# A change to a kernel

A Trainium2 kernel in Tile for eight cores. Each change is traced through the code before it is run; then its result is given, and at the end why.

## The inputs

From the reference program:

~~~python
D_MODEL = 1024
BATCH = 1
SEQ = 512
DEPTH = 2
N_MIXERS = 2
N_SSD_LAYERS = (DEPTH + 1) // 2
N_DSA_LAYERS = DEPTH // 2
EPS = 1e-6
SSD_EXPAND = 2
SSD_D_INNER = SSD_EXPAND * D_MODEL
SSD_HEAD_DIM = 64
SSD_HEADS = SSD_D_INNER // SSD_HEAD_DIM
SSD_GROUPS = 8
SSD_HEADS_PER_GROUP = SSD_HEADS // SSD_GROUPS
SSD_STATE = 128
SSD_CONV = 4
SSD_CHUNK = 128
SSD_GN = SSD_GROUPS * SSD_STATE
SSD_CONV_DIM = SSD_D_INNER + 2 * SSD_GN
SSD_PROJ = SSD_D_INNER + SSD_CONV_DIM + SSD_HEADS
ATT_HEADS = 16
ATT_KV_HEADS = 4
ATT_Q_PER_KV = ATT_HEADS // ATT_KV_HEADS
ATT_HEAD_DIM = 64
IDX_HEADS = 8
IDX_HEAD_DIM = 64
TOPK_MAX = 256
Q_BLOCK = 128
DSA_Q_END = ATT_HEADS * ATT_HEAD_DIM
DSA_K_END = DSA_Q_END + ATT_KV_HEADS * ATT_HEAD_DIM
DSA_V_END = DSA_K_END + ATT_KV_HEADS * ATT_HEAD_DIM
DSA_QI_END = DSA_V_END + IDX_HEADS * IDX_HEAD_DIM
DSA_KI_END = DSA_QI_END + IDX_HEAD_DIM
DSA_PROJ = DSA_KI_END + IDX_HEADS
MOE_GROUPS = 4
MOE_EXPERTS_PER_GROUP = 4
MOE_TOPK = 2
~~~

The reference program's inputs, by name, type and shape, before any split over the cores:

~~~text
x: bfloat16 [1, 512, 1024]
c: bfloat16 [1, 1024]
ada_w: bfloat16 [2, 1024, 6144]
ada_b: bfloat16 [2, 6144]
norm_mix: bfloat16 [2, 1024]
norm_ffn: bfloat16 [2, 1024]
ssd_w_in: bfloat16 [1, 1024, 6176]
ssd_conv_w: bfloat16 [1, 4, 4096]
ssd_conv_b: bfloat16 [1, 4096]
ssd_dt_bias: bfloat16 [1, 32]
ssd_a_log: bfloat16 [1, 32]
ssd_d: bfloat16 [1, 32]
ssd_norm: bfloat16 [1, 2048]
ssd_w_out: bfloat16 [1, 2048, 1024]
dsa_w_in: bfloat16 [1, 1024, 2120]
dsa_q_norm: bfloat16 [1, 64]
dsa_k_norm: bfloat16 [1, 64]
dsa_w_out: bfloat16 [1, 1024, 1024]
moe_w_group: bfloat16 [2, 1024, 4]
moe_b_group: bfloat16 [2, 4]
moe_w_expert: bfloat16 [2, 1024, 16]
moe_b_expert: bfloat16 [2, 16]
moe_w1: bfloat16 [2, 16, 1024, 256]
moe_w3: bfloat16 [2, 16, 1024, 256]
moe_w2: bfloat16 [2, 16, 256, 1024]
~~~

## The kernel

This version passes the check below. Parts that the changes do not touch are left out, as marked.

~~~python
import concourse.bass as bass
from concourse import mybir
from concourse.masks import make_identity
F32 = mybir.dt.float32
BF = mybir.dt.bfloat16
F16 = mybir.dt.float16
FR = mybir.dt.float32r
I32 = mybir.dt.int32
AF = mybir.ActivationFunctionType
ALU = mybir.AluOpType
AX = mybir.AxisListType
ET = mybir.EngineType
G8 = [list(range(8))]
EPS = 1e-6
NEG = -1e30
def input_shard_spec():
    e8 = ("core_a", "core_b", "hbm")
    return {
        "ada_w": (None, None, e8),
        "ada_b": (None, e8),
        "moe_w1": (None, e8, None, None),
        "moe_w3": (None, e8, None, None),
        "moe_w2": (None, e8, None, None),
    }
def kernel(tc, ins, outs):
    nc = tc.nc
    V, S, PE, GP, SY = nc.vector, nc.scalar, nc.tensor, nc.gpsimd, nc.sync
    out = outs[0]
    pid = nc.partition_id()
    def mm(o, l, r, start, stop, **kw):
        PE.matmul(o, l, r, start=start, stop=stop, **kw)
    def bc(cc, d, s, p, q):
        kind, p = p
        return cc.remote_dma_broadcast_einops(d, s, remote_sem=cc.sems[q], sizes={"a": 16} if "(c a)" in p else None, **{kind: p})
    def gather(dst, src, pat):
        with tc.collective(replica_groups=G8, shared_outs=[d for d in dst], sems=1) as cc:
            tot = 0
            for d, s, p in zip(dst, src, pat):
                tot += bc(cc, d, s, p, 0)
            cc.wait_inc(cc.sems[0], tot, acquire=[d for d in dst])
    from contextlib import ExitStack
    with ExitStack() as es:
        cst = es.enter_context(tc.sbuf_pool(name="cst", bufs=1))
        ps = es.enter_context(tc.psum_pool(name="ps", bufs=8))
        def bank(shape, dt=F32):
            return ps.tile(shape, dt, name="bank", tag="bank")
        identf = cst.tile([128, 128], F32, name="identf")
        identb = cst.tile([128, 128], BF, name="identb")
        make_identity(nc, identb[:])
        io = cst.tile([128, 624], I32, name="io")
        GP.iota(io[:], pattern=[[1, 624]], base=-112, channel_multiplier=0)
        pc = cst.tile([128, 1], I32, name="pc")
        GP.iota(pc[:], pattern=[[0, 1]], base=0, channel_multiplier=1)
        make_identity(nc, identf[:])
        epsc = cst.tile([128, 1], F32, name="epsc")
        V.memset(epsc[:], EPS)
        ones = cst.tile([128, 128], F32, name="ones")
        V.memset(ones[:], 1.0)
        blk = cst.tile([128, 128], F32, name="blk")
        V.memset(blk[:], 0.0)
        V.memset(blk[0:64, 0:64], 1.0)
        V.memset(blk[64:128, 64:128], 1.0)
        onek = cst.tile([1, 128], BF, name="onek")
        V.memset(onek[:], 1.0)
        oner = cst.tile([1, 64], BF, name="oner")
        V.memset(oner[:], 1.0)
        sel = cst.tile([4, 512], F32, name="sel")
        GP.memset(sel[:], 1.0)
        GP.affine_select(out=sel[:], in_=sel[:], pattern=[[1, 512]], compare_op=ALU.is_ge, fill=0.0, base=0, channel_multiplier=-128)
        GP.affine_select(out=sel[:], in_=sel[:], pattern=[[-1, 512]], compare_op=ALU.is_ge, fill=0.0, base=127, channel_multiplier=128)
        ntri = cst.tile([128, 4, 128], BF, name="ntri")
        GP.memset(ntri[:], 0.0)
        GP.affine_select(out=ntri[:], in_=ntri[:], pattern=[[0, 4], [1, 128]], compare_op=ALU.is_ge, fill=NEG, base=0, channel_multiplier=-1)
        dsel = cst.tile([128, 128], F32, name="dsel")
        V.tensor_add(dsel[:, 0:64], identf[:, 0:64], identf[:, 64:128])
        V.tensor_copy(dsel[:, 64:128], dsel[:, 0:64])
        maskb = cst.tile([128, 512], F32, name="maskb")
        x0T = cst.tile([128, 8, 64], F32, name="x0T")
        x1T = cst.tile([128, 8, 64], F32, name="x1T")
        modA = [cst.tile([128, 8, 6], F32, name=f"modA{i}") for i in range(2)]
        vT = cst.tile([128, 52], F32, name="vT")
        aM = [cst.tile([128, 8], F32, name=f"aM{i}") for i in range(4)]
        wr = [cst.tile([128, 8, 20], BF, name=f"wr{i}") for i in range(2)]
        br = [cst.tile([1, 20], BF, name=f"br{i}") for i in range(2)]
        qn = cst.tile([128, 2], F32, name="qn")
        hsq = cst.tile([128, 8, 64], F32, name="hsq")
        xa = cst.tile([128, 8, 64], F32, name="xa")
        aS = cst.tile([128, 8, 64], F32, name="aS")
        sr = cst.tile([128, 4, 64], F32, name="sr")
        hx = cst.tile([128, 2, 8, 64], F16, name="hx")
        rbias = [cst.tile([64, 20], F32, name=f"rbias{n}") for n in range(2)]
        scol = cst.tile([64, 4], F32, name="scol")
        wb = [cst.tile([128, 8], F32, name=f"wb{n}") for n in range(2)]
        shb = [cst.tile([128, 8, 2], BF, name=f"shb{n}") for n in range(3)]
        selc = cst.tile([2, 256], FR, name="selc")
        dum = cst.tile([128, 1], F32, name="dum")
        wp = es.enter_context(tc.sbuf_pool(name="wp", bufs=1))
        w1 = wp.tile([128, 2, 8, 256], BF, name="w1")
        w3 = wp.tile([128, 2, 8, 256], BF, name="w3")
        w2 = wp.tile([128, 2, 2, 1024], BF, name="w2")
        def load_w13(i, e):
            SY.dma_start(out=w1[:, e], in_=ins["moe_w1"][i, e].rearrange("(k p) f -> p k f", p=128))
            SY.dma_start(out=w3[:, e], in_=ins["moe_w3"][i, e].rearrange("(k p) f -> p k f", p=128))
        def load_w2(i):
            for e in range(2):
                SY.dma_start(out=w2[:, e], in_=ins["moe_w2"][i, e].rearrange("(f p) d -> p f d", p=128))
        def mod(i, j):
            return modA[i][:].rearrange("p r j -> p (r j)")[:, 8 * j:8 * j + 8]
        def rsqrt(y, v, n):
            S.activation(y, v, AF.Sqrt, bias=epsc[0:y.shape[0], :], scale=1.0 / n)
            V.reciprocal(y, y)
        pAg = tc.sbuf_pool(name="pA", bufs=1)
        pA = pAg.__enter__()
        t = lambda shape, dt, name, **k: pA.tile(shape, dt, name=name, **k)
        vrow = t([52, 128], BF, "vrow")
        x_sb = t([128, 4, 1024], BF, "x_sb", tag="xsb")
        xv = ins["x"][0].rearrange("(c p) d -> p c d", p=128)
        S.activation(dum[:], epsc[:], AF.Silu)
        S.dma_start(out=vrow[0:8, :], in_=ins["c"][0].rearrange("(k p) -> k p", p=128))
        for h in range(2):
            SY.dma_start(out=x_sb[:, 2 * h:2 * h + 2], in_=xv[:, 2 * h:2 * h + 2])
        adaw = [cst.tile([128, 8, 768], BF, name=f"adaw{i}", tag="adaw") for i in range(2)]
        S.dma_start(out=vrow[40:52, :], in_=ins["ada_b"].rearrange("i (j p) -> (i j) p", p=128))
        S.dma_start(out=vrow[8:24, :], in_=ins["norm_mix"].rearrange("i (k p) -> (i k) p", p=128))
        S.dma_start(out=vrow[24:40, :], in_=ins["norm_ffn"].rearrange("i (k p) -> (i k) p", p=128))
        wib = t([128, 8, 772], BF, "wib", tag="wout")
        win = ins["ssd_w_in"][0].rearrange("(k p) n -> p k n", p=128)
        def load_ada(i):
            for h in range(4):
                SY.dma_start(out=adaw[i][:, 2 * h:2 * h + 2], in_=ins["ada_w"][i].rearrange("(k p) n -> p k n", p=128)[:, 2 * h:2 * h + 2])
        load_ada(0)
        def load_bc(h):
            k = slice(4 * h, 4 * h + 4)
            SY.dma_start(out=wib[:, k, 512:640], in_=win[:, k, bass.ds(pid * 128 + 4096, 128)])
            SY.dma_start(out=wib[:, k, 640:768], in_=win[:, k, bass.ds(pid * 128 + 5120, 128)])
        SY.dma_start(out=wib[:, :, 768:772], in_=win[:, :, bass.ds(pid * 4 + 6144, 4)])
        load_bc(0)
        crow = t([20, 128], BF, "crow")
        nrow = t([1, 256], BF, "nrow")
        def load_conv():
            cw, cbs = ins["ssd_conv_w"][0], ins["ssd_conv_b"]
            SY.dma_start(out=crow[0:4, :], in_=cw[:, bass.ds(pid * 256, 128)])
            SY.dma_start(out=crow[4:8, :], in_=cw[:, bass.ds(pid * 256 + 128, 128)])
            SY.dma_start(out=crow[8:12, :], in_=cw[:, bass.ds(pid * 128 + 2048, 128)])
            SY.dma_start(out=crow[12:16, :], in_=cw[:, bass.ds(pid * 128 + 3072, 128)])
            SY.dma_start(out=crow[16:18, :], in_=cbs[0, bass.ds(pid * 256, 256)].rearrange("(b p) -> b p", p=128))
            SY.dma_start(out=crow[18:19, :], in_=cbs[0:1, bass.ds(pid * 128 + 2048, 128)])
            SY.dma_start(out=crow[19:20, :], in_=cbs[0:1, bass.ds(pid * 128 + 3072, 128)])
            SY.dma_start(out=nrow[:], in_=ins["ssd_norm"][0:1, bass.ds(pid * 256, 256)])
        load_conv()
        h4 = t([4, 3], BF, "h4")
        for q, nm in enumerate(["ssd_dt_bias", "ssd_a_log", "ssd_d"]):
            SY.dma_start(out=h4[:, q:q + 1], in_=ins[nm][0, bass.ds(pid * 4, 4)].rearrange("(t c) -> t c", c=1))
        mloc = [cst.tile([128, 6], F32, name=f"mloc{i}") for i in range(2)]
        wi = cst.tile([128, 8, 772], FR, name="wi", tag="wi")
        xo = t([64, 1024], BF, "xo")
        def load_rest():
            V.tensor_copy(wib[0:1, 0, 0:2], mloc[0][0:1, 0:2])
            V.tensor_copy(wib[0:1, 0, 256:258], mloc[0][0:1, 0:2])
            for c0 in (512, 640):
                V.tensor_copy(wib[0:1, 4, c0:c0 + 2], mloc[0][0:1, 0:2])
            load_bc(1)
            SY.dma_start(out=wib[:, :, 256:512], in_=win[:, :, bass.ds(pid * 256 + 2048, 256)])
            SY.dma_start(out=wib[:, :, 0:256], in_=win[:, :, bass.ds(pid * 256, 256)])
            for c in range(4):
                SY.dma_start(out=xo[16 * c:16 * c + 16, :], in_=ins["x"][0, bass.ds(pid * 16 + 128 * c, 16), :])
            load_ada(1)
            for i in range(2):
                SY.dma_start(out=wr[i][:, :, 0:4], in_=ins["moe_w_group"][i].rearrange("(k p) n -> p k n", p=128))
                SY.dma_start(out=wr[i][:, :, 4:20], in_=ins["moe_w_expert"][i].rearrange("(k p) n -> p k n", p=128))
                SY.dma_start(out=br[i][:, 0:4], in_=ins["moe_b_group"][i:i + 1, :])
                SY.dma_start(out=br[i][:, 4:20], in_=ins["moe_b_expert"][i:i + 1, :])
            for b in range(2):
                SY.dma_start(out=qnb[64 * b:64 * b + 64, 0:1], in_=ins["dsa_q_norm"][0].rearrange("(t c) -> t c", c=1))
                SY.dma_start(out=qnb[64 * b:64 * b + 64, 1:2], in_=ins["dsa_k_norm"][0].rearrange("(t c) -> t c", c=1))
        qnb = cst.tile([128, 2], BF, name="qnb")
        def warm(n, l, r):
            p = bank([128, 512])
            for _ in range(n):
                mm(p[0:l.shape[1], 0:r.shape[1]], l, r, True, True)
        msg = tc.manual_schedule(engines={ET.PE, ET.DVE, ET.Activation, ET.Pool, ET.SP})
        msg.__enter__()
        tp = bank([128, 512], BF)
        ss = t([128, 4], F32, "ss")
        rs = t([128, 4], F32, "rs")
        junks = t([128, 2, 1024], BF, "junks", tag="Xd")
        cond = t([128, 8], F32, "cond")
        chl = t([128, 8, 2], BF, "chl")
        def xstat(c):
            junk = junks[:, c % 2]
            if c % 2:
                V.tensor_tensor_reduce(junk, x_sb[:, c, :], x_sb[:, c, :], 1.0, 0.0, ALU.mult, ALU.add, ss[:, c:c + 1])
            else:
                S.activation(junk, x_sb[:, c, :], AF.Square, accum_out=ss[:, c:c + 1])
        xstat(0)
        xstat(1)
        PE.transpose(tp[:, 0:8], vrow[0:8, :], identb[0:8, 0:8])
        S.activation(cond[:], tp[:, 0:8], AF.Silu)
        S.activation(dum[:], epsc[:], AF.Sqrt)
# ... lines 200 to 203 left out
        rsqrt(rs[:], ss[:], 1024)
        dg = t([128, 4, 128], F32, "dg", tag="prev")
        for c in range(4):
            V.tensor_scalar(dg[:, c], identf[:], rs[:, c:c + 1], None, ALU.mult)
        S.activation(dum[:], epsc[:], AF.Exp)
        tps = [bank([128, 2, 512], BF) for k in range(4)]
        for c in range(4):
            for k in range(8):
                PE.transpose(tps[k // 2][:, k % 2, 128 * c:128 * c + 128], x_sb[:, c, 128 * k:128 * k + 128], identb[:])
        rbp = bank([128, 512])
        def ada_mm(i, h, p):
            for j in range(6):
                for k in range(2 * h, 2 * h + 2):
                    mm(p[:, j, h, :], adaw[i][:, k, 128 * j:128 * j + 128], chl[:, k, :], k % 2 == 0, k % 2 == 1)
        def ada_send(i, p):
            V.tensor_reduce(mloc[i][:], p[:].rearrange("p j h q -> p j (h q)"), axis=AX.X, op=ALU.add)
            V.tensor_add(mloc[i][:], mloc[i][:], vT[:, 40 + 6 * i:46 + 6 * i])
            gather([modA[i][:]], [mloc[i][:]], [("repeat", "R p f -> S p R f")])
        def ada_fin(i):
            V.scalar_tensor_tensor(aM[2 * i][:], mod(i, 1), 1.0, vT[:, 8 + 8 * i:16 + 8 * i], ALU.add, ALU.mult)
            V.scalar_tensor_tensor(aM[2 * i + 1][:], mod(i, 4), 1.0, vT[:, 24 + 8 * i:32 + 8 * i], ALU.add, ALU.mult)
        tp = bank([128, 512], BF)
        PE.transpose(tp[:, 0:52], vrow[:], identb[0:52, 0:52])
        warm(1, identb[:], x_sb[:, 3, 0:512])
        for c in range(4):
            mm(rbp[:, 128 * c:128 * c + 128], ones[:], dg[:, c], True, True)
        rb = t([128, 512], F32, "rb", tag="BT")
        V.tensor_copy(rb[:], rbp[:])
        V.tensor_copy(vT[:], tp[:, 0:52])
        pad = bank([128, 6, 4, 2])
        ada_mm(0, 0, pad)
        ada_mm(0, 1, pad)
        ada_mm(0, 2, pad)
        ada_mm(0, 3, pad)
        hh = cst.tile([128, 8, 512], FR, name="hh", tag="hh")
        xr = [t([128, 4, 512], F32, f"xr{q}", tag=f"xr{q}") for q in range(2)]
        def xmul(k):
            V.tensor_mul(xr[k // 2][:, 2 * (k % 2):2 * (k % 2) + 2, :], tps[k][:], rb[:].unsqueeze(1).to_broadcast([128, 2, 512]))
        def hmul(k, eng):
            if eng is V:
                V.tensor_scalar(hh[:, k, :], xr[k // 4][:, k % 4, :], aM[0][:, k:k + 1], mod(0, 0)[:, k:k + 1], ALU.mult, ALU.add)
            else:
                S.activation(hh[:, k, :], xr[k // 4][:, k % 4, :], AF.Identity, bias=mod(0, 0)[:, k:k + 1], scale=aM[0][:, k:k + 1])
        ada_send(0, pad)
        GP.tensor_copy(wi[:, :, 768:772], wib[:, :, 768:772])
        GP.tensor_copy(wi[:, 0:4, 512:640], wib[:, 0:4, 512:640])
        GP.tensor_copy(wi[:, 0:4, 640:768], wib[:, 0:4, 640:768])
        load_rest()
        wout = t([128, 16, 1024], BF, "wout", tag="wout")
        warm(6, identb[:], x_sb[:, 3, 0:512])
        xmul(0)
        ada_fin(0)
        hmul(0, S)
        h4f = t([4, 3], F32, "h4f")
        V.tensor_copy(h4f[:], h4[:])
        hmul(1, S)
        xmul(1)
        hmul(2, S)
        nA = t([4, 1], F32, "nA")
        S.activation(nA[:], h4f[:, 1:2], AF.Exp)
        S.activation(dum[0:4, :], h4f[:, 0:1], AF.Softplus)
        hmul(3, V)
# ... lines 266 to 268 left out
        dd4 = t([4, 4], F32, "dd4")
        V.tensor_scalar(dd4[:], identf[0:4, 0:4], h4f[:, 2:3], None, ALU.mult)
        xmul(3)
        hmul(6, V)
# ... lines 273 to 278 left out
        for q in range(4):
            SY.dma_start(out=wout[:, 4 * q:4 * q + 4], in_=ins["ssd_w_out"][0].rearrange("(k p) n -> p k n", p=128)[:, 4 * q:4 * q + 4])
        load_w13(0, 0)
        def split_sh(n, i, j):
            V.tensor_copy(shb[n][:, :, 0], mod(i, j))
            V.tensor_sub(shb[n][:, :, 1], mod(i, j), shb[n][:, :, 0])
        def router_bias(i):
            p = bank([64, 64])
            for k in range(8):
                mm(p[0:2, 0:20], shb[2 * i][:, k, :], wr[i][:, k, :], k == 0, k == 7)
            row = cst.tile([2, 20], F32, name="row")
            V.tensor_copy(row[:], p[0:2, 0:20])
            p2 = bank([64, 20])
            mm(p2[:], ones[0:2, 0:64], row[:], True, False)
            mm(p2[:], oner[:], br[i][:], False, True)
            V.tensor_copy(rbias[i][:], p2[:])
        def scale_col():
            p = bank([64, 1])
            mm(p[:], sr[0:1, 1], ones[0:1, 0:1], True, True)
            V.tensor_copy(scol[:, 0:1], p[:])
        def shift_bias(i, e):
            wbp = bank([128, 4, 2])
            for f in range(2):
                for q, w in enumerate((w1, w3)):
                    for k in range(8):
                        mm(wbp[:, 2 * f + q, :], w[:, e, k, 128 * f:128 * f + 128], shb[2 * i][:, k, :], k == 0, k == 7)
            V.tensor_reduce(wb[i][:, 4 * e:4 * e + 4], wbp[:], axis=AX.X, op=ALU.add)
        tpc = bank([128, 512], BF)
        dk = bank([128, 512])
        tcp = dk[:, 8:56].rearrange("p (a c j) -> p a c j", a=3, c=4)
        def projs(cols, hook=None):
            out = [bank([128, 512]) for _ in cols]
            for k in range(8):
                for p, (c0, w) in zip(out, cols):
                    mm(p[0:w, :], wi[:, k, c0:c0 + w], hh[:, k, :], k == 0, k == 7)
                if hook and k == 3:
                    hook()
            return out
        def small():
            PE.transpose(tpc[:, 0:20], crow[:], identb[0:20, 0:20])
            mm(dk[:, 256:512], onek[:], nrow[:], True, True)
            mm(dk[:, 0:4], ones[0:4, :], dd4[:], True, True)
        pdt, pB_, pC_ = projs([(768, 4), (512, 128), (640, 128)], small)
        cT = t([128, 20], F32, "cT")
        V.tensor_copy(cT[:], tpc[:, 0:20])
        selr = t([36, 512], FR, "selr")
        Ahl = t([36, 512], FR, "Ahl")
        for z in (selr, Ahl):
            V.tensor_scalar(z[0:36, :], x_sb[0:36, 0, 0:512], 0.0, None, ALU.mult)
        V.tensor_copy(selr[0:4, :], sel[:])
        V.tensor_copy(selr[32:36, :], sel[:])
        zer = t([128, 4], F32, "zer")
        V.memset(zer[:], 0.0)
        us = [t([128, 516], FR, f"u{q}") for q in range(4)]
        for u in us:
            V.tensor_copy(u[:, 0:3], zer[:, 0:3])
        dgc = t([128, 16, 128], FR, "dgc", tag="xsb")
        def taps(tt):
            for j in range(4):
                V.tensor_scalar(dgc[:, 4 * tt + j, :], identf[:], cT[:, 4 * tt + j:4 * tt + j + 1], None, ALU.mult)
        taps(2)
        taps(3)
        (px0,) = projs([(256, 128)])
        (px1,) = projs([(384, 128)])
        dtT = t([4, 512], F32, "dtT")
        S.activation(dtT[:], pdt[0:4, :], AF.Softplus, bias=h4f[:, 0:1])
        dA = t([4, 512], F32, "dA")
        V.tensor_scalar(dA[:], dtT[:], nA[:, 0:1], -1.0, ALU.mult, ALU.mult)
        S.copy(us[2][:, 3:515], pB_[:])
        S.copy(us[3][:, 3:515], pC_[:])
        S.activation(dum[0:4, :], h4f[:, 0:1], AF.Exp)
        S.copy(us[0][:, 3:515], px0[:])
        Acs = t([4, 512], F32, "Acs")
        for c in range(4):
            V.tensor_tensor_scan(Acs[:, 128 * c:128 * c + 128], ones[0:4, :], dA[:, 128 * c:128 * c + 128], 0.0, ALU.mult, ALU.add)
        V.tensor_copy(Ahl[0:4, :], Acs[:])
        Re = t([4, 4, 4], F32, "Re")
        V.tensor_mul(Re[:], identf[0:4, 0:4].unsqueeze(1).to_broadcast([4, 4, 4]), Acs[:, 127:512:128].unsqueeze(2).to_broadcast([4, 4, 4]))
        V.tensor_sub(Ahl[32:36, :], Acs[:], Ahl[0:4, :])
        taps(0)
        for c in range(4):
            PE.transpose(tcp[:, 0, c, :], dtT[:, 128 * c:128 * c + 128], identf[0:4, 0:4])
            PE.transpose(tcp[:, 1, c, :], Acs[:, 128 * c:128 * c + 128], identf[0:4, 0:4])
        mm(dk[:, 40:56], ones[0:4, :], Re[:].rearrange("p c j -> p (c j)"), True, True)
        cols = t([128, 4, 4], F32, "cols")
        ncol = t([128, 4, 4], F32, "ncol")
        ce = t([128, 3, 4, 4], F32, "ce")
        V.tensor_scalar(ncol[:], tcp[:, 1], -1.0, None, ALU.mult)
        V.tensor_copy(cols[:], tcp[:, 0])
        V.tensor_copy(ce[:, 0], tcp[:, 2])
        V.tensor_add(ce[:, 1], ce[:, 0], ncol[:])
        V.tensor_copy(ce[:, 2], tcp[:, 1])
        chd, decE, eA = ce[:, 0], ce[:, 1], ce[:, 2]
        V.tensor_copy(us[1][:, 3:515], px1[:])
        taps(1)
        Dm = t([128, 4, 4, 128], F32, "Dm", tag="xr1")
        dp = [None] * 4
        def dsum(j):
            dp[j] = bank([128, 512])
            mm(dp[j][:], selr[:, 128 * j:128 * j + 128], Ahl[:], True, False)
            mm(dp[j][:], identb[:], ntri[:].rearrange("p c l -> p (c l)"), False, True)
        def decay(j):
            for c in range(4):
                S.activation(Dm[:, c, j, :], dp[j][:, 128 * c:128 * c + 128], AF.Exp, bias=ncol[:, c, j:j + 1])
        def conv(tt, u):
            p = bank([128, 512])
            for j in range(4):
                mm(p[:], dgc[:, 4 * tt + j, :], u[:, j:j + 512], j == 0, j == 3)
            return p
        for j in range(4):
            dsum(j)
        pv = [None] * 4
        S.activation(ce[:], ce[:], AF.Exp)
        for j in range(4):
            decay(j)
        pv[2] = conv(2, us[2])
        pv[3] = conv(3, us[3])
        def zproj(p, c):
            for k in range(8):
                mm(p[:, c % 2, :], hh[:, k, 128 * c:128 * c + 128], wi[:, k, 0:256], k == 0, k == 7)
        zp = [bank([128, 2, 256])]
        zproj(zp[0], 0)
        pv[0] = conv(0, us[0])
        pv[1] = conv(1, us[1])
        zproj(zp[0], 1)
        dtE = t([128, 3, 4], F32, "dtE")
        V.tensor_mul(dtE[:], cols[:, 0:3], decE[:, 0:3])
        V.tensor_scalar(sr[:, 0].rearrange("p (c a) -> p c a", c=4), rb[:].rearrange("p (c t) -> p c t", c=4)[:, :, bass.ds(pid * 16, 16)], 1.0, None, ALU.min)
        V.reciprocal(sr[:, 1], sr[:, 0])
        V.tensor_copy(selc[:], sel[0:2, 0:256])
        GP.tensor_mul(aS[:], aM[1][:].unsqueeze(2).to_broadcast([128, 8, 64]), sr[:, 0].unsqueeze(1).to_broadcast([128, 8, 64]))
        nwb = t([128, 256], F32, "nwb", tag="dA")
        V.tensor_copy(nwb[:], dk[:, 256:512])
        dskip = t([128, 4], F32, "dskip")
        V.tensor_copy(dskip[:], dk[:, 0:4])
        split_sh(0, 0, 3)
        iof = t([128, 1024], F32, "iof", tag="Xe")
        V.tensor_copy(iof[:, 0:624], io[:])
        pf = t([128, 4], F32, "pf")
        V.tensor_copy(pf[:, 0:1], pc[:])
        V.tensor_scalar(pf[:, 1:2], pf[:, 0:1], 64.0, -64.0, ALU.is_ge, ALU.mult)
        V.tensor_add(pf[:, 0:1], pf[:, 0:1], pf[:, 1:2])
        V.tensor_copy(pf[:, 2:3], pf[:, 0:1])
        for m in range(1, 4):
            V.tensor_scalar(pf[:, 1:2], pf[:, 0:1], 16.0 * m, 112.0, ALU.is_ge, ALU.mult)
            V.tensor_add(pf[:, 2:3], pf[:, 2:3], pf[:, 1:2])
        V.tensor_scalar(iof[:, 0:624], iof[:, 0:624], pf[:, 2:3], NEG, ALU.is_gt, ALU.mult)
        V.tensor_copy(maskb[:], iof[:, bass.ds(112 - pid * 16, 512)])
        BT = t([128, 512], F32, "BT", tag="BT")
        CT = t([128, 512], F32, "CT")
        xs = t([128, 2, 512], F32, "xs")
        szt = t([128, 4, 256], F32, "szt")
        S.activation(dum[0:4, :], h4f[:, 0:1], AF.Silu)
        for tt, o in ((2, BT[:]), (3, CT[:]), (0, xs[:, 0, :]), (1, xs[:, 1, :])):
            S.activation(o, pv[tt][:], AF.Silu, bias=cT[:, 16 + tt:17 + tt])
        def zsilu(p, cp):
            S.activation(szt[:, 2 * cp:2 * cp + 2, :], p[:], AF.Silu)
        bp = bank([128, 4, 128])
        for c in range(4):
            PE.transpose(bp[:, c, :], BT[:, 128 * c:128 * c + 128], identf[:])
        cb = bank([128, 4, 128])
        for c in range(4):
            mm(cb[:, c, :], BT[:, 128 * c:128 * c + 128], CT[:, 128 * c:128 * c + 128], True, True)
        Bt = t([128, 4, 128], F32, "Bt", tag="u0")
        V.tensor_copy(Bt[:], bp[:])
        cbs = t([128, 4, 128], F32, "cbs", tag="u1")
        xp = [bank([128, 2, 4, 64]) for _ in range(2)]
        for c in range(4):
            for q in range(2):
                PE.transpose(xp[c // 2][:, c % 2, 2 * q:2 * q + 2, :].rearrange("p j d -> p (j d)"), xs[:, q, 128 * c:128 * c + 128], identf[:])
        S.copy(cbs[:], cb[:])
        zsilu(zp[0], 0)
        def dmul(j):
            if j < 2:
                V.tensor_mul(Dm[:, :, j, :], Dm[:, :, j, :], cb[:])
            else:
                GP.tensor_mul(Dm[:, :, j, :], Dm[:, :, j, :], cbs[:])
        Xd = t([128, 4, 4, 64], F32, "Xd", tag="Xd")
        Xe = t([128, 4, 4, 64], F32, "Xe", tag="Xe")
        XD = t([128, 8, 4, 64], F32, "XD", tag="xr0")
        dmul(2)
        dmul(3)
        dmul(0)
        for c0, n in ((0, 2), (2, 1)):
            V.tensor_mul(Xe[:, c0:c0 + n], xp[c0 // 2][:, 0:n], dtE[:, c0:c0 + n, :].unsqueeze(3).to_broadcast([128, n, 4, 64]))
        def xdt(cp):
            r = slice(2 * cp, 2 * cp + 2)
            V.tensor_mul(Xd[:, r], xp[cp][:], cols[:, r, :].unsqueeze(3).to_broadcast([128, 2, 4, 64]))
        for cp in range(2):
            for j in range(4):
                S.activation(XD[:, 2 * cp:2 * cp + 2, j, :], xp[cp][:, :, j, :], AF.Copy, scale=dskip[:, j:j + 1])
        zp.append(bank([128, 2, 256]))
        zproj(zp[1], 2)
        prev = t([128, 4, 4, 64], F32, "prev", tag="prev")
        y2 = t([128, 4, 256], F32, "y2", tag="xsb")
        yb = [None] * 4
        spv = [None] * 3
        def states(c):
            if c != 1:
                spv[c] = bank([128, 2, 4, 64])
            else:
                spv[1] = spv[0]
            mm(spv[c][:, c % 2].rearrange("p j d -> p (j d)"), Bt[:, c, :], Xe[:, c].rearrange("p j d -> p (j d)"), True, True)
        def carry(c):
            if c == 0:
                V.tensor_copy(prev[:, 1], spv[0][:, 0])
            else:
                for j in range(4):
                    V.scalar_tensor_tensor(prev[:, c + 1, j], prev[:, c, j], chd[:, c, j:j + 1], spv[c][:, c % 2, j], ALU.mult, ALU.add)
        def ydiag(c):
            yb[c] = yb[c] or bank([128, 2, 256])
            for j in range(4):
                mm(yb[c][:, 0, 64 * j:64 * j + 64], Dm[:, c, j, :], Xd[:, c, j, :], True, True)
        def yoff(c):
            yb[c] = bank([128, 2, 256])
            mm(yb[c][:, 1, :], CT[:, 128 * c:128 * c + 128], prev[:, c].rearrange("p j d -> p (j d)"), True, True)
        def yscale(c):
            o = XD[:, 4 + c]
            for j in range(4):
                S.activation(o[:, j, :], yb[c][:, 1, 64 * j:64 * j + 64], AF.Copy, scale=eA[:, c, j:j + 1])
            GP.tensor_add(XD[:, c], XD[:, c], o)
        yTb = [None] * 2
        ysend = [t([128, 8, 2, 2, 32], BF, f"ysend{f}", tag=f"u{2 + f}") for f in range(2)]
        def yA(c):
            V.tensor_add(y2[:, c], yb[c][:, 0, :], XD[:, c].rearrange("p j d -> p (j d)"))
            V.tensor_mul(y2[:, c], y2[:, c], szt[:, c])
        def ySq(c):
            S.activation(szt[:, c], y2[:, c], AF.Square, accum_out=ss[:, c:c + 1])
            S.activation(rs[:, c:c + 1], ss[:, c:c + 1], AF.Sqrt, bias=epsc[:], scale=1.0 / 256)
        def yB(c):
            V.reciprocal(rs[:, c:c + 1], rs[:, c:c + 1])
            V.scalar_tensor_tensor(y2[:, c], y2[:, c], rs[:, c:c + 1], nwb[:], ALU.mult, ALU.mult)
            if c % 2 == 0:
                yTb[c // 2] = bank([128, 2, 2, 128])
            for q in range(2):
                PE.transpose(yTb[c // 2][:, c % 2, q, :], y2[:, c, 128 * q:128 * q + 128], identf[:])
        def yC(f):
            yq = yTb[f][:].rearrange("p c q (s a) -> p q s c a", s=8)
            o = ysend[f][:].rearrange("p s q h (c a) -> p q h s c a", c=2)
            for q in range(2):
                S.copy(o[:, q, 0], yq[:, q])
            for q in range(2):
                V.tensor_sub(o[:, q, 1], yq[:, q], o[:, q, 0])
        xdt(0)
        for c in range(3):
            states(c)
        carry(0)
        xdt(1)
        dmul(1)
        zproj(zp[1], 3)
        zsilu(zp[1], 1)
        S.activation(dum[:], szt[:, 3, 0:1], AF.Sqrt, scale=0.0)
        carry(1)
        carry(2)
        ydiag(0)
        yoff(1)
        ydiag(1)
        yoff(2)
        yoff(3)
        ydiag(2)
        ydiag(3)
        tp = bank([128, 512], BF)
        for k in range(8):
            PE.transpose(tp[:, 64 * k:64 * k + 64], xo[:, 128 * k:128 * k + 128], identb[0:64, 0:64])
        yA(0)
        yscale(1)
        ySq(0)
        yA(1)
        yB(0)
        yscale(2)
        ySq(1)
        yscale(3)
        yA(2)
        yB(1)
        ySq(2)
        yA(3)
        yC(0)
        ySq(3)
        yB(2)
        yB(3)
        yC(1)
        S.copy(x0T[:].rearrange("p k t -> p (k t)"), tp[:])
        pad = bank([128, 6, 4, 2])
        for h in range(4):
            ada_mm(1, h, pad)
        router_bias(0)
        scale_col()
        shift_bias(0, 0)
        warm(6, identb[:], wout[:, 0, 0:512])
        yrecv = t([128, 2, 8, 2, 2, 32], BF, "yrecv", tag="Xe")
        with tc.collective(replica_groups=G8, shared_outs=[yrecv[:, f] for f in range(2)], sems=2) as cc:
            inc = [bc(cc, yrecv[:, f].rearrange("p r t h i -> p r (t h i)"), ysend[f][:].rearrange("p s t h i -> p s (t h i)"), ("rearrange", "R p S f -> S p R f"), f) for f in range(2)]
            for f in range(2):
                cc.wait_inc(cc.sems[f], inc[f], acquire=[yrecv[:, f]])
        wq = cst.tile([128, 8, 1536], BF, name="wq", tag="wi")
        wix = cst.tile([128, 8, 584], BF, name="wix", tag="adaw")
        wdin = ins["dsa_w_in"][0].rearrange("(k p) n -> p k n", p=128)
        def gate(dst, src):
            V.tensor_copy(dst, src)
        def load_q(q):
            SY.dma_start(out=wq[:, :, 512 * q:512 * q + 512], in_=wdin[:, :, 512 * q:512 * q + 512])
# ... lines 580 to 587 left out
        SY.dma_start(out=wix[:], in_=wdin[:, :, 1536:2120])
        load_q(2)
        def load_dsa(src):
            gate(wq[0:1, 0, 0:2], src)
            gate(wq[0:1, 0, 512:514], src)
            load_q(0)
            load_q(1)
        def load_wo(src):
            wo = cst.tile([128, 8, 1024], BF, name="wo", tag="hh")
            gate(wo[0:1, :, 0], src)
            for b in range(2):
                SY.dma_start(out=wo[:, 4 * b:4 * b + 4], in_=ins["dsa_w_out"][0].rearrange("(k p) n -> p k n", p=128)[:, 4 * b:4 * b + 4])
            return wo
        def resid(pc, po, x, g, xo_):
            sl = slice(2 * pc, 2 * pc + 2)
            for dd in range(2):
                d = 2 * pc + dd
                V.scalar_tensor_tensor(xo_[:, d, :], po[:, dd, :], g[:, d:d + 1], x[:, d, :], ALU.mult, ALU.add)
            V.tensor_mul(hx[:, 0, sl], xo_[:, sl], aS[:, sl])
            S.activation(hsq[:, sl], xo_[:, sl], AF.Square)
        def stat_mm(d, p, c=None, start=False, stop=False):
            mm(p[:], ones[:], hsq[:, d], start, stop)
            if c is not None:
                mm(c[:], hsq[:, d], ones[:, 0:1], start, stop)
        def norm(p):
            S.activation(sr[:, 2], p[:], AF.Sqrt, bias=epsc[:], scale=1.0 / 1024)
            V.reciprocal(sr[:, 2], sr[:, 2])
            V.tensor_mul(sr[:, 3], sr[:, 2], sr[:, 1])
        def scale_next(n):
            V.tensor_scalar(sr[:, 0], sr[:, 2], 1.0, None, ALU.min)
            V.reciprocal(sr[:, 1], sr[:, 0])
            GP.tensor_mul(aS[:], aM[n][:].unsqueeze(2).to_broadcast([128, 8, 64]), sr[:, 0].unsqueeze(1).to_broadcast([128, 8, 64]))
        def router(i, rp, pc):
            for k in (2 * pc, 2 * pc + 1):
                for q in range(2):
                    mm(rp[:], hx[:, q, k, :], wr[i][:, k, :], k == 0 and q == 0, k == 7 and q == 1)
        def proj_out(i, hall, hst, mms, x, g, xo_):
            col = bank([64, 1])
            rp = bank([64, 20])
            with tc.collective(replica_groups=G8, shared_outs=hall, sems=4) as cc:
                inc = []
                for pc in range(4):
# ... lines 630 to 633 left out
                    resid(pc, po, x, g, xo_)
                    sl = slice(2 * pc, 2 * pc + 2)
                    inc.append(bc(cc, hall[pc].rearrange("p r k t -> p r (k t)"), hx[:, 0, sl].rearrange("p k t -> p (k t)"), ("repeat", "R p f -> S p R f"), pc))
                    GP.tensor_mul(xa[:, sl], xo_[:, sl], aS[:, sl])
# ... lines 638 to 640 left out
                for pc in range(4):
                    cc.wait_inc(cc.sems[pc], inc[pc], acquire=[hall[pc]])
            S.activation(dum[:], hsq[:, 7, 0:1], AF.Sqrt, scale=0.0)
            stat_mm(0, hst, col, start=True)
            stat_mm(1, hst, col)
            return col, rp
        ada_send(1, pad)
        hst = bank([128, 64])
        hall = cst.tile([128, 4, 8, 2, 64], F16, name="hallA", tag="hh")
        hall = [hall[:, pc] for pc in range(4)]
        def ssd_out(pc, po):
            for dd in range(2):
                d = 2 * pc + dd
                for k in range(16):
                    for q in range(2):
                        mm(po[:, dd, :], wout[:, k, 128 * d:128 * d + 128], yrecv[:, :, k // 2, k % 2, q, :], k == 0 and q == 0, k == 15 and q == 1)
# ... lines 657 to 663 left out
        t2 = lambda shape, dt, name, **k: pB.tile(shape, dt, name=name, **k)
        def make_h(sh, hl):
            for f in range(2):
                s = slice(4 * f, 4 * f + 4)
                b = sh[:, s].unsqueeze(2).to_broadcast([128, 4, 64])
                V.tensor_mul(xa[:, s], xa[:, s], sr[:, 3].unsqueeze(1).to_broadcast([128, 4, 64]))
                V.tensor_add(hl[:, 0, s, :], xa[:, s], b)
            for f in range(2):
                s = slice(4 * f, 4 * f + 4)
                b = sh[:, s].unsqueeze(2).to_broadcast([128, 4, 64])
                (GP if f else V).tensor_add(xa[:, s], xa[:, s], b)
                (GP if f else V).tensor_sub(hl[:, 1, s, :], xa[:, s], hl[:, 0, s, :])
        PIECES = [[0, 1], [2, 3], [4, 5], [6], [7]]
        EF = [(0, 0), (0, 1), (1, 0), (1, 1)]
# ... lines 678 to 681 left out
            def hidden(n, part):
                e, f = EF[n]
                for q, k in part:
                    mm(pp[n][q][:], (w1, w3)[q][:, e, k, 128 * f:128 * f + 128], hall[k // 2][:, :, k % 2, :], k == 0, k == 7)
            def post1(n):
                t1 = t2([128, 512], F32, "s", tag="s", bufs=4)
                V.tensor_mul(t1[:], pp[n][0][:], rbc[:])
                S.activation(t1[:], t1[:], AF.Silu, bias=wb[i][:, 2 * n:2 * n + 1])
                t1s.append(t1)
            def post3(n):
                V.tensor_mul(t3[:, n], pp[n][1][:], rbc[:])
            def fin(m):
                em, fm = EF[m]
                (V if m % 2 else GP).tensor_mul(t1s[m][:], t1s[m][:], cb[em][:])
                V.scalar_tensor_tensor(hid[:, em, fm, :], t3[:, m], wb[i][:, 2 * m + 1:2 * m + 2], t1s[m][:], ALU.add, ALU.mult)
# ... lines 697 to 802 left out
        def attention_bias():
            kqb = bank([128, 5, 2])
            for b in range(2):
                for k in range(8):
                    mm(kqb[64 * b:64 * b + 64, 0, :], wix[:, k, 512:576], shb[1][:, k, :], k == 0, k == 7)
            for q4 in range(4):
                for k in range(8):
                    mm(kqb[:, 1 + q4, :], wix[:, k, 128 * q4:128 * q4 + 128], shb[1][:, k, :], k == 0, k == 7)
            V.tensor_reduce(bkq[:], kqb[:], axis=AX.X, op=ALU.add)
        def late0(cr):
            load_dsa(cr[0:1, 0, 0:2])
            scale_next(2)
# ... lines 815 to 856 left out
        def pj(o, cols_ap):
            for k in range(8):
                for q in range(2):
                    mm(o, cols_ap(k), hl[:, q, k, :], k == 0 and q == 0, k == 7 and q == 1)
# ... lines 861 to 943 left out
        L = t2([128, 128], F32, "L")
# ... lines 945 to 973 left out
        on = t2([128, 8, 64], BF, "on")
# ... lines 975 to 986 left out
        def att_out(pc, po):
            for dd in range(2):
                d = 2 * pc + dd
                for k in range(8):
                    mm(po[:, dd, :], wo[:, k, 128 * d:128 * d + 128], oT[:, k, :], k == 0, k == 7)
# ... lines 992 to 1009 left out
~~~

## The check

Each version is built for the chip and then run in the instruction-level simulator with its race detector on. The run must end, and the outputs must be finite and agree with the reference within bounds. A version can fail by a data race, a semaphore race, a deadlock, NaN or inf, wrong values, a read of memory that it has not written, or a refusal by the build. The simulator fills memory that was never written with NaN and refuses most reads of bytes that still belong to an earlier tile. Tile gives a tile its slot at its first write; tiles of one tag take their slots in the order in which the code first writes them, while other ready work may be reordered; a deadlock over slots is found when the kernel is built.

## Change 1, to the kernel above

~~~diff
--- before.py
+++ after.py
@@ -68,9 +68,6 @@
         GP.memset(sel[:], 1.0)
         GP.affine_select(out=sel[:], in_=sel[:], pattern=[[1, 512]], compare_op=ALU.is_ge, fill=0.0, base=0, channel_multiplier=-128)
         GP.affine_select(out=sel[:], in_=sel[:], pattern=[[-1, 512]], compare_op=ALU.is_ge, fill=0.0, base=127, channel_multiplier=128)
-        ntri = cst.tile([128, 4, 128], BF, name="ntri")
-        GP.memset(ntri[:], 0.0)
-        GP.affine_select(out=ntri[:], in_=ntri[:], pattern=[[0, 4], [1, 128]], compare_op=ALU.is_ge, fill=NEG, base=0, channel_multiplier=-1)
         dsel = cst.tile([128, 128], F32, name="dsel")
         V.tensor_add(dsel[:, 0:64], identf[:, 0:64], identf[:, 64:128])
         V.tensor_copy(dsel[:, 64:128], dsel[:, 0:64])
@@ -129,6 +126,9 @@
             for h in range(4):
                 SY.dma_start(out=adaw[i][:, 2 * h:2 * h + 2], in_=ins["ada_w"][i].rearrange("(k p) n -> p k n", p=128)[:, 2 * h:2 * h + 2])
         load_ada(0)
+        h4 = t([4, 3], BF, "h4")
+        for q, nm in enumerate(["ssd_dt_bias", "ssd_a_log", "ssd_d"]):
+            SY.dma_start(out=h4[:, q:q + 1], in_=ins[nm][0, bass.ds(pid * 4, 4)].rearrange("(t c) -> t c", c=1))
         def load_bc(h):
             k = slice(4 * h, 4 * h + 4)
             SY.dma_start(out=wib[:, k, 512:640], in_=win[:, k, bass.ds(pid * 128 + 4096, 128)])
@@ -148,9 +148,6 @@
             SY.dma_start(out=crow[19:20, :], in_=cbs[0:1, bass.ds(pid * 128 + 3072, 128)])
             SY.dma_start(out=nrow[:], in_=ins["ssd_norm"][0:1, bass.ds(pid * 256, 256)])
         load_conv()
-        h4 = t([4, 3], BF, "h4")
-        for q, nm in enumerate(["ssd_dt_bias", "ssd_a_log", "ssd_d"]):
-            SY.dma_start(out=h4[:, q:q + 1], in_=ins[nm][0, bass.ds(pid * 4, 4)].rearrange("(t c) -> t c", c=1))
         mloc = [cst.tile([128, 6], F32, name=f"mloc{i}") for i in range(2)]
         wi = cst.tile([128, 8, 772], FR, name="wi", tag="wi")
         xo = t([64, 1024], BF, "xo")
@@ -321,10 +318,15 @@
         pdt, pB_, pC_ = projs([(768, 4), (512, 128), (640, 128)], small)
         cT = t([128, 20], F32, "cT")
         V.tensor_copy(cT[:], tpc[:, 0:20])
+        dgc = t([128, 16, 128], FR, "dgc", tag="xsb")
+        def taps(tt):
+            for j in range(4):
+                V.tensor_scalar(dgc[:, 4 * tt + j, :], identf[:], cT[:, 4 * tt + j:4 * tt + j + 1], None, ALU.mult)
+        taps(2)
         selr = t([36, 512], FR, "selr")
         Ahl = t([36, 512], FR, "Ahl")
         for z in (selr, Ahl):
-            V.tensor_scalar(z[0:36, :], x_sb[0:36, 0, 0:512], 0.0, None, ALU.mult)
+            V.tensor_scalar(z[0:36, :], hh[0:36, 0, :], 0.0, None, ALU.mult)
         V.tensor_copy(selr[0:4, :], sel[:])
         V.tensor_copy(selr[32:36, :], sel[:])
         zer = t([128, 4], F32, "zer")
@@ -332,11 +334,6 @@
         us = [t([128, 516], FR, f"u{q}") for q in range(4)]
         for u in us:
             V.tensor_copy(u[:, 0:3], zer[:, 0:3])
-        dgc = t([128, 16, 128], FR, "dgc", tag="xsb")
-        def taps(tt):
-            for j in range(4):
-                V.tensor_scalar(dgc[:, 4 * tt + j, :], identf[:], cT[:, 4 * tt + j:4 * tt + j + 1], None, ALU.mult)
-        taps(2)
         taps(3)
         (px0,) = projs([(256, 128)])
         (px1,) = projs([(384, 128)])
@@ -348,6 +345,7 @@
         S.copy(us[3][:, 3:515], pC_[:])
         S.activation(dum[0:4, :], h4f[:, 0:1], AF.Exp)
         S.copy(us[0][:, 3:515], px0[:])
+        S.copy(us[1][:, 3:515], px1[:])
         Acs = t([4, 512], F32, "Acs")
         for c in range(4):
             V.tensor_tensor_scan(Acs[:, 128 * c:128 * c + 128], ones[0:4, :], dA[:, 128 * c:128 * c + 128], 0.0, ALU.mult, ALU.add)
@@ -356,6 +354,7 @@
         V.tensor_mul(Re[:], identf[0:4, 0:4].unsqueeze(1).to_broadcast([4, 4, 4]), Acs[:, 127:512:128].unsqueeze(2).to_broadcast([4, 4, 4]))
         V.tensor_sub(Ahl[32:36, :], Acs[:], Ahl[0:4, :])
         taps(0)
+        taps(1)
         for c in range(4):
             PE.transpose(tcp[:, 0, c, :], dtT[:, 128 * c:128 * c + 128], identf[0:4, 0:4])
             PE.transpose(tcp[:, 1, c, :], Acs[:, 128 * c:128 * c + 128], identf[0:4, 0:4])
@@ -369,17 +368,16 @@
         V.tensor_add(ce[:, 1], ce[:, 0], ncol[:])
         V.tensor_copy(ce[:, 2], tcp[:, 1])
         chd, decE, eA = ce[:, 0], ce[:, 1], ce[:, 2]
-        V.tensor_copy(us[1][:, 3:515], px1[:])
-        taps(1)
         Dm = t([128, 4, 4, 128], F32, "Dm", tag="xr1")
         dp = [None] * 4
         def dsum(j):
             dp[j] = bank([128, 512])
-            mm(dp[j][:], selr[:, 128 * j:128 * j + 128], Ahl[:], True, False)
-            mm(dp[j][:], identb[:], ntri[:].rearrange("p c l -> p (c l)"), False, True)
+            mm(dp[j][:], selr[:, 128 * j:128 * j + 128], Ahl[:], True, True)
         def decay(j):
-            for c in range(4):
-                S.activation(Dm[:, c, j, :], dp[j][:, 128 * c:128 * c + 128], AF.Exp, bias=ncol[:, c, j:j + 1])
+            d = Dm[:, :, j, :]
+            V.tensor_add(d, dp[j][:].rearrange("p (c l) -> p c l", c=4), ncol[:, :, j:j + 1].to_broadcast([128, 4, 128]))
+            GP.affine_select(out=d, in_=d, pattern=[[0, 4], [1, 128]], compare_op=ALU.is_ge, fill=NEG, base=0, channel_multiplier=-1)
+            S.activation(d, d, AF.Exp)
         def conv(tt, u):
             p = bank([128, 512])
             for j in range(4):
@@ -391,16 +389,11 @@
         S.activation(ce[:], ce[:], AF.Exp)
         for j in range(4):
             decay(j)
-        pv[2] = conv(2, us[2])
-        pv[3] = conv(3, us[3])
+        for tt in (2, 3, 0, 1):
+            pv[tt] = conv(tt, us[tt])
         def zproj(p, c):
             for k in range(8):
                 mm(p[:, c % 2, :], hh[:, k, 128 * c:128 * c + 128], wi[:, k, 0:256], k == 0, k == 7)
-        zp = [bank([128, 2, 256])]
-        zproj(zp[0], 0)
-        pv[0] = conv(0, us[0])
-        pv[1] = conv(1, us[1])
-        zproj(zp[0], 1)
         dtE = t([128, 3, 4], F32, "dtE")
         V.tensor_mul(dtE[:], cols[:, 0:3], decE[:, 0:3])
         V.tensor_scalar(sr[:, 0].rearrange("p (c a) -> p c a", c=4), rb[:].rearrange("p (c t) -> p c t", c=4)[:, :, bass.ds(pid * 16, 16)], 1.0, None, ALU.min)
@@ -447,31 +440,33 @@
             for q in range(2):
                 PE.transpose(xp[c // 2][:, c % 2, 2 * q:2 * q + 2, :].rearrange("p j d -> p (j d)"), xs[:, q, 128 * c:128 * c + 128], identf[:])
         S.copy(cbs[:], cb[:])
+        xT = t([128, 4, 4, 64], F32, "xT", tag="selr2")
+        for cp in range(2):
+            S.copy(xT[:, 2 * cp:2 * cp + 2], xp[cp][:])
+        zp = [bank([128, 2, 256])]
+        zproj(zp[0], 0)
+        zproj(zp[0], 1)
         zsilu(zp[0], 0)
         def dmul(j):
-            if j < 2:
-                V.tensor_mul(Dm[:, :, j, :], Dm[:, :, j, :], cb[:])
-            else:
-                GP.tensor_mul(Dm[:, :, j, :], Dm[:, :, j, :], cbs[:])
+            (V if j < 2 else GP).tensor_mul(Dm[:, :, j, :], Dm[:, :, j, :], cbs[:])
         Xd = t([128, 4, 4, 64], F32, "Xd", tag="Xd")
         Xe = t([128, 4, 4, 64], F32, "Xe", tag="Xe")
         XD = t([128, 8, 4, 64], F32, "XD", tag="xr0")
         dmul(2)
         dmul(3)
-        dmul(0)
         for c0, n in ((0, 2), (2, 1)):
-            V.tensor_mul(Xe[:, c0:c0 + n], xp[c0 // 2][:, 0:n], dtE[:, c0:c0 + n, :].unsqueeze(3).to_broadcast([128, n, 4, 64]))
+            V.tensor_mul(Xe[:, c0:c0 + n], xT[:, c0:c0 + n], dtE[:, c0:c0 + n, :].unsqueeze(3).to_broadcast([128, n, 4, 64]))
         def xdt(cp):
             r = slice(2 * cp, 2 * cp + 2)
-            V.tensor_mul(Xd[:, r], xp[cp][:], cols[:, r, :].unsqueeze(3).to_broadcast([128, 2, 4, 64]))
+            V.tensor_mul(Xd[:, r], xT[:, r], cols[:, r, :].unsqueeze(3).to_broadcast([128, 2, 4, 64]))
         for cp in range(2):
-            for j in range(4):
-                S.activation(XD[:, 2 * cp:2 * cp + 2, j, :], xp[cp][:, :, j, :], AF.Copy, scale=dskip[:, j:j + 1])
+            r = slice(2 * cp, 2 * cp + 2)
+            GP.tensor_mul(XD[:, r], xT[:, r], dskip[:].unsqueeze(1).unsqueeze(3).to_broadcast([128, 2, 4, 64]))
         zp.append(bank([128, 2, 256]))
         zproj(zp[1], 2)
         prev = t([128, 4, 4, 64], F32, "prev", tag="prev")
         y2 = t([128, 4, 256], F32, "y2", tag="xsb")
-        yb = [None] * 4
+        yb, yo = [None] * 4, [None] * 4
         spv = [None] * 3
         def states(c):
             if c != 1:
@@ -486,21 +481,21 @@
                 for j in range(4):
                     V.scalar_tensor_tensor(prev[:, c + 1, j], prev[:, c, j], chd[:, c, j:j + 1], spv[c][:, c % 2, j], ALU.mult, ALU.add)
         def ydiag(c):
-            yb[c] = yb[c] or bank([128, 2, 256])
+            yb[c] = bank([128, 256])
             for j in range(4):
-                mm(yb[c][:, 0, 64 * j:64 * j + 64], Dm[:, c, j, :], Xd[:, c, j, :], True, True)
+                mm(yb[c][:, 64 * j:64 * j + 64], Dm[:, c, j, :], Xd[:, c, j, :], True, True)
         def yoff(c):
-            yb[c] = bank([128, 2, 256])
-            mm(yb[c][:, 1, :], CT[:, 128 * c:128 * c + 128], prev[:, c].rearrange("p j d -> p (j d)"), True, True)
+            yo[c] = bank([128, 256])
+            mm(yo[c][:], CT[:, 128 * c:128 * c + 128], prev[:, c].rearrange("p j d -> p (j d)"), True, True)
         def yscale(c):
             o = XD[:, 4 + c]
             for j in range(4):
-                S.activation(o[:, j, :], yb[c][:, 1, 64 * j:64 * j + 64], AF.Copy, scale=eA[:, c, j:j + 1])
+                S.activation(o[:, j, :], yo[c][:, 64 * j:64 * j + 64], AF.Copy, scale=eA[:, c, j:j + 1])
             GP.tensor_add(XD[:, c], XD[:, c], o)
         yTb = [None] * 2
         ysend = [t([128, 8, 2, 2, 32], BF, f"ysend{f}", tag=f"u{2 + f}") for f in range(2)]
         def yA(c):
-            V.tensor_add(y2[:, c], yb[c][:, 0, :], XD[:, c].rearrange("p j d -> p (j d)"))
+            V.tensor_add(y2[:, c], yb[c][:], XD[:, c].rearrange("p j d -> p (j d)"))
             V.tensor_mul(y2[:, c], y2[:, c], szt[:, c])
         def ySq(c):
             S.activation(szt[:, c], y2[:, c], AF.Square, accum_out=ss[:, c:c + 1])
@@ -522,8 +517,9 @@
         xdt(0)
         for c in range(3):
             states(c)
+        xdt(1)
+        dmul(0)
         carry(0)
-        xdt(1)
         dmul(1)
         zproj(zp[1], 3)
         zsilu(zp[1], 1)
@@ -537,6 +533,9 @@
         yoff(3)
         ydiag(2)
         ydiag(3)
+        pad = bank([128, 6, 4, 2])
+        for h in range(4):
+            ada_mm(1, h, pad)
         tp = bank([128, 512], BF)
         for k in range(8):
             PE.transpose(tp[:, 64 * k:64 * k + 64], xo[:, 128 * k:128 * k + 128], identb[0:64, 0:64])
@@ -552,19 +551,16 @@
         yB(1)
         ySq(2)
         yA(3)
+        router_bias(0)
+        scale_col()
+        shift_bias(0, 0)
+        yB(2)
         yC(0)
         ySq(3)
-        yB(2)
         yB(3)
         yC(1)
         S.copy(x0T[:].rearrange("p k t -> p (k t)"), tp[:])
-        pad = bank([128, 6, 4, 2])
-        for h in range(4):
-            ada_mm(1, h, pad)
-        router_bias(0)
-        scale_col()
-        shift_bias(0, 0)
-        warm(6, identb[:], wout[:, 0, 0:512])
+        warm(8, identb[:], wout[:, 0, 0:512])
         yrecv = t([128, 2, 8, 2, 2, 32], BF, "yrecv", tag="Xe")
         with tc.collective(replica_groups=G8, shared_outs=[yrecv[:, f] for f in range(2)], sems=2) as cc:
             inc = [bc(cc, yrecv[:, f].rearrange("p r t h i -> p r (t h i)"), ysend[f][:].rearrange("p s t h i -> p s (t h i)"), ("rearrange", "R p S f -> S p R f"), f) for f in range(2)]
~~~

### Trace

1. Hunks in order.
 - `ntri` (cst, 1024 bytes per partition) and its two Pool writes go.
 - The `h4` tile and its three DMAs move ahead of `load_bc`.
 - `dgc` (tag `xsb`) and `taps(2)` move ahead of `selr`/`Ahl`, whose zeroing now reads `hh` instead of `x_sb`.
 - `us[1]` is copied by ScalarE earlier; `taps(1)` follows `taps(0)`.
 - `dsum` is one matmul. `decay` is an add, a Pool `affine_select` and one Exp.
 - The convs run 2, 3, 0, 1; `zp[0]` moves after `xp`.
 - New `xT` (tag `selr2`, 4096 bytes) feeds `Xe`, `Xd` and `XD`; `dmul` reads `cbs`.
 - `yb` and `yo` get separate banks.
 - `dmul(0)` and `xdt(1)` precede `carry(0)`.
 - `pad` precedes `tp`; router, scale and shift work moves between `yA(3)` and `yB(2)`; `warm` is 8.

2. `ntri`. The only printed reader was the second matmul of `dsum`, which is removed too. Left-out lines are not guessed at.

3. `h4`. `t` and `pid` exist before the new place, and the first read is `V.tensor_copy(h4f[:], h4[:])`, much later. The tile dependency carries the DMA wait.

4. Does moving `dgc` free `x_sb` too early? `taps(2)` is the first write to the `xsb` slot. The `x_sb` readers are `xstat`, the transposes into `tps` and `warm(…, x_sb[:, 3, 0:512])`, all earlier in the code. The old late reader was the zeroing line, now `V.tensor_scalar(z[0:36, :], hh[0:36, 0, :], 0.0, …)`. `hh[:, 0, :]` was written by `hmul(0, S)` and consumed by `projs`, so it is finite, and 0 times it is 0. Shapes are [36, 512] on both sides. Had the `x_sb` read remained, it would have come after its successor; the replacement removes that.

5. `selr` rows 0-3 and 32-35 hold `sel`, and the rest are zero. `Ahl` rows 0-3 hold the rounded Acs, and 32-35 the remainder. One matmul with start and stop both True gives `dp[j][s, 128c+l]` = Acs of head j at l. No second matmul needs the open group.

6. `decay(0)`: `d = Dm[:, :, 0, :]` is [128, 4, 128]; `ncol[:, :, 0:1]` broadcasts to it. VectorE has one PSUM input and one SBUF input, which the Trainium skill's PSUM page allows (at most one tensor input from PSUM). The sum is Acs_l − Acs_s. `affine_select` is Pool on SBUF only, keeping l − s ≥ 0 and else filling −1e30, before the Exp. Can Exp overflow for l < s? Those entries are replaced first, so Exp gives 0 there. j = 1, 2 and 3 only shift the head. The result equals the old bias-and-mask form.

7. `Dm` has tag `xr1`; its readers `hmul(4..7)` precede `projs`. Its first writer is now VectorE, and Tile orders it after those reads.

8. `us[1]`: columns 0-2 come from `zer`, 3-514 from `px1`. Conv j = 3 reads 3:515, in range. `taps(1)` writes dgc 4-7 and `conv(1)` reads 4-7. `cT` is copied before `taps(2)`.

9. PSUM slots, early part. At `projs`, pdt, pB_, pC_, tpc, dk, px0 and px1 make 7; all but dk have readers before `dsum`. dk plus four dp is 5. Each dp is read by `decay` before the convs, so dk plus four pv is 5. dk is read by `nwb` and `dskip`, and each pv by its Silu, before `bp`. Then bp, cb, xp0 and xp1 are 4, each with its last reader before `zp[0]`: `Bt`, `cbs`, `xT`. This is lighter than before.

10. `zp[0]`: c = 0 fills column half 0 and finishes; c = 1 starts half 1. The second start clears bits, but the first group is already complete.

11. `xT` is written by two `S.copy` calls, cp 0 and 1, covering all four chunks. `Xe` reads 0:3, `Xd` both halves and `XD` both halves, all later. For `XD`, `dskip[:]` goes [128,4] to [128,1,4,1] to [128,2,4,64], three free dimensions, all SBUF, legal on Pool. The arithmetic matches the old scaled copy. `XD` slots 4-7 are written by `yscale` before being added.

12. Space. With 32-byte padding, cst by printed tiles: small ones to `dum` 26656, adaw 12288, mloc 64, wi 24704, hh 16384, qnb 32, row 96: 80224. wp is 24576. pA: vrow 256, xsb 8192, wout 32768, crow 256, nrow 512, h4 32, xo 2048, ss/rs 64, Xd 4096, cond/chl 64, prev 4096, BT 2048, xr 16384, h4f/nA/dd4 96, cT 96, selr/Ahl 4096, zer 32, u0-u3 8320, dtT/dA/Acs 6144, Re to ce 384, dtE 64, dskip 32, Xe 4096, pf 32, CT 2048, xs 4096, szt 4096: 104448. The old total is 209248; minus 1024 plus 4096 is 212320. The Trainium skill's SBUF page gives about 208 KiB usable, so some 500 bytes remain. The sum is tight, and left-out tiles would count, but printed lines do not overflow it.

13. `dmul` reading `cbs`: cbs (tag u1) is written after `conv(1)` in PE order. `dmul(0)` and `dmul(1)` precede `ydiag(0)`, so all four heads are masked and scaled in time.

14. PSUM slots, late part. `carry(2)` frees spv, and `zsilu(zp[1], 1)` frees zp[1]. Then yb0, yo1, yb1, yo2, yo3, yb2 and yb3 are 7, pad is 8, and `tp` is a ninth. Can this close a cycle? `tp`'s first transpose must wait for a release. `yA(0)` reads yb0, on VectorE, needing `ydiag(0)`, `XD` and `szt`, none of which needs `tp`. VectorE work before `yA(0)` needs PE only up to `states`. `yoff(1..3)` depend on the carries, also earlier. So `yA(0)` runs while PE waits and hands over its bank. An allocator insisting on one global order would object, but the stated order is over each tag's first writes, and other engines' ready work can proceed.

15. Next, `yB(0)` needs a bank: yb1 after `yA(1)` and yo1 after `yscale(1)` both precede it. At `router_bias`, pad, tp and yTb0 are live, plus p and p2 in turn. yTb1 comes at `yB(2)`. All fit in 8.

16. Moved work: `router_bias` needs `shb[0]`, `wr` and `br`; `scale_col` needs `sr[:, 1]`; `shift_bias` needs `w1` and `w3`. All have earlier writers. `ada_mm(1)` needs `adaw[1]`, loaded in `load_rest`. `yB(2)` needs `rs[:, 2]` from `ySq(2)`, placed before; `yC(0)` needs c = 0 and 1, done; `yB(3)` follows `ySq(3)`.

17. Split banks: `yb[c][:, 64j:64j+64]` uses complete start/stop matmuls, and `yA` reads all 256 columns. For c = 0 there is no `yo`, and `yscale(0)` is never called.

18. Weighing. No wrong value or unwritten read is found. The riskiest new access is `tp` as ninth bank, closed by `yA(0)` reading yb0 independently; next is the margin of some 500 bytes. The forecast is a pass, with slot deadlock and lack of space as remaining risks.

Verdict before the run: it passes the check (chance of passing: 67 in 100).

### Result

The version passed the check.

## Why change 1 passed

A near version deadlocked:

~~~text
concourse.bass_interp.DeadlockException: Deadlock detected!
Tile dgc_454 (needed by I-455, InstTensorScalarPtr from kernel.py::324) is waiting for a slot of tag 'xsb' of pool 'pA' (bufs=1); all of that tag's slots are held by x_sb_180.
If the tiles on a line above must be live at the same time, raise bufs= for their tag or give some of them another tag.
Core 0, ins I-456, InstTensorScalarPtr from kernel.py::324 deadlocked waiting for instruction I-455, InstTensorScalarPtr from kernel.py::324 to start in instruction I-456
Core 0, ins I-457, InstTensorScalarPtr from kernel.py::324 deadlocked waiting for instruction I-456, InstTensorScalarPtr from kernel.py::324 to start in instruction I-457
[cut]
~~~

From that version to this one:

~~~diff
--- before.py
+++ after.py
@@ -327,5 +327,5 @@
         Ahl = t([36, 512], FR, "Ahl")
         for z in (selr, Ahl):
-            V.tensor_scalar(z[0:36, :], x_sb[0:36, 0, 0:512], 0.0, None, ALU.mult)
+            V.tensor_scalar(z[0:36, :], hh[0:36, 0, :], 0.0, None, ALU.mult)
         V.tensor_copy(selr[0:4, :], sel[:])
         V.tensor_copy(selr[32:36, :], sel[:])
@@ -377,6 +377,6 @@
             d = Dm[:, :, j, :]
             V.tensor_add(d, dp[j][:].rearrange("p (c l) -> p c l", c=4), ncol[:, :, j:j + 1].to_broadcast([128, 4, 128]))
+            GP.affine_select(out=d, in_=d, pattern=[[0, 4], [1, 128]], compare_op=ALU.is_ge, fill=NEG, base=0, channel_multiplier=-1)
             S.activation(d, d, AF.Exp)
-            GP.affine_select(out=d, in_=d, pattern=[[0, 4], [1, 128]], compare_op=ALU.is_ge, fill=0.0, base=0, channel_multiplier=-1)
         def conv(tt, u):
             p = bank([128, 512])
~~~

The place most open to a break is the single slot of tag `xsb` in pool `pA`, held by `x_sb` until its last reader is done. The change moves `taps(2)`, the first write of `dgc` (tag `xsb`), ahead of the zeroing of `selr` and `Ahl`. In the near version that zeroing still read `x_sb[0:36, 0, 0:512]`. VectorE then had to write `dgc` before an instruction later in its own order that still needed `x_sb`; inside `tc.manual_schedule`, whose engines include `ET.DVE`, that order is likely what kept the read from going first. The message says this: `dgc_454` waits for a slot of tag `xsb` (bufs=1), held by `x_sb_180`, and the following `InstTensorScalarPtr` instructions wait behind I-455.

The passing line is `V.tensor_scalar(z[0:36, :], hh[0:36, 0, :], 0.0, None, ALU.mult)`. `hh` is not under tag `xsb`, is written by `hmul(0, S)` and is finite there, so the product is 0 and the last late reader of `x_sb` is gone.

The near version also masked after the Exp with `fill=0.0`; here `fill=NEG` precedes the Exp. The message does not bear on that order; masking first keeps entries with l < s from being exponentiated unmasked.

The rule, a slot passing on only after its holder's last access, comes from the message and the stated slot rules.

On a chip. No chip run of this version is shown, and a pass in the simulator leaves that open.

The trace in hindsight. The forecast was right. Step 4 decided it: it named the late `x_sb` read and the `hh` line that removes it, and saw that the read would have come after its successor. Step 18 does not name that place among its risks, though the near version's deadlock lay there.

Step 11 says that `XD` slots 4-7 are written by `yscale`. Only `yscale(1)`, `yscale(2)` and `yscale(3)` are called, so slots 5-7 are written and added, and slot 4 is neither written nor read, which agrees with step 17 and does no harm.

Step 12's sum rests partly on an assumed padding and omits left-out tiles; the pass settles the space doubt for the build. Step 14's ninth bank is settled as well.

To carry over. When a tile that takes over a single-slot tag is moved earlier in a manually scheduled kernel, list every remaining access of the old holder and check that none follows the new tile's first write on the same engine, and that none on another engine waits for that write or for work behind it.
